# RWKV-7 chunk recurrence: four of the masked per-chunk products merged into shared-stationary matmuls, two operands per instruction

A Trainium2 kernel in raw Bass, reviewed for correctness before it was run.

## The reference

~~~python
import jax
import jax.numpy as jnp
from jax import lax
import numpy as np
D_MODEL = 1024
BATCH = 1
SEQ = 256
DEPTH = 2
DEC_BATCH = 8
DEC_SEQ = 1
PAST_LEN = 2048
PAGE_SIZE = 128
HEAD_SIZE = 64
N_HEADS = D_MODEL // HEAD_SIZE
DECAY_LORA = 64
AAA_LORA = 64
GATE_LORA = 128
CONV_WIDTH = 31
D_FF = ((8 * D_MODEL // 3 + 127) // 128) * 128
N_EXPERTS = 8
TOP_K = 2
D_FF_EXPERT = D_FF // 2
N_RWKV = (DEPTH + 1) // 2
N_CONV = DEPTH // 2
RMS_EPS = 1e-6
LN_EPS = 1e-5
GN_EPS = 64e-5
kernel_name = "rwkv7_conformer_conv_hybrid_adaln_step"
def rms_norm(x, g):
    xf = x.astype(jnp.float32)
    y = xf * lax.rsqrt(jnp.mean(xf * xf, axis=-1, keepdims=True) + RMS_EPS)
    return (y * g.astype(jnp.float32)).astype(x.dtype)
def adaln(c, w, b, n):
    p = jax.nn.silu(c) @ w + b
    return jnp.split(p, n, axis=-1)
def modulate(h, shift, scale):
    return h * (1 + scale[:, None, :]) + shift[:, None, :]
def rwkv7_time_mix(h, shift_prev, s0, mu, w_r, w_k, w_v, w_o, w0, w1, w2, a0, a1, a2,
                   g1, g2, k_k, k_a, r_k, lnx_g, lnx_b):
    B, T, D = h.shape
    f32 = jnp.float32
    h_prev = jnp.concatenate([shift_prev[:, None, :].astype(h.dtype), h[:, :-1]], axis=1)
    xx = h_prev - h
    xr, xw, xk, xv, xa, xg = [h + xx * mu[i] for i in range(6)]
    r = xr @ w_r
    k = xk @ w_k
    v = xv @ w_v
    w_raw = (w0 + jnp.tanh(xw @ w1) @ w2).astype(f32)
    log_decay = -jnp.exp(-jax.nn.softplus(-w_raw) - 0.5)
    a = jax.nn.sigmoid((a0 + (xa @ a1) @ a2).astype(f32))
    g = jax.nn.sigmoid(xg @ g1) @ g2
    def heads(t):
        return t.astype(f32).reshape(B, T, N_HEADS, HEAD_SIZE)
    kk = heads(k * k_k)
    kk = kk / jnp.maximum(jnp.sqrt(jnp.sum(kk * kk, axis=-1, keepdims=True)), 1e-12)
    k_eff = k.astype(f32) * (1 + (a - 1) * k_a.astype(f32))
    rh, kh, vh, ah = heads(r), heads(k_eff), heads(v), heads(a)
    decay = jnp.exp(heads(log_decay))
    def tm(t):
        return jnp.swapaxes(t, 0, 1)
    def step(S, inp):
        r_t, w_t, k_t, v_t, a_t, b_t = inp
        sa = jnp.einsum('bhij,bhj->bhi', S, a_t)
        S = S * w_t[:, :, None, :] + sa[..., None] * b_t[:, :, None, :] + v_t[..., None] * k_t[:, :, None, :]
        y = jnp.einsum('bhij,bhj->bhi', S, r_t)
        return S, y
    s_final, ys = lax.scan(step, s0.astype(f32),
                           (tm(rh), tm(decay), tm(kh), tm(vh), tm(-kk), tm(kk * ah)))
    y = jnp.swapaxes(ys, 0, 1)
    mean = jnp.mean(y, axis=-1, keepdims=True)
    var = jnp.mean(jnp.square(y - mean), axis=-1, keepdims=True)
    yn = ((y - mean) * lax.rsqrt(var + GN_EPS)).reshape(B, T, D) * lnx_g.astype(f32) + lnx_b.astype(f32)
    bonus = (jnp.sum(rh * kh * r_k.astype(f32), axis=-1, keepdims=True) * vh).reshape(B, T, D)
    out = ((yn + bonus).astype(h.dtype) * g) @ w_o
    return out, h[:, -1], s_final.astype(h.dtype)
def conformer_conv(h, buf, pw1_w, pw1_b, dw_w, dw_b, ln_g, ln_b, pw2_w, pw2_b):
    D = h.shape[-1]
    u = h @ pw1_w + pw1_b
    u = u[..., :D] * jax.nn.sigmoid(u[..., D:])
    full = jnp.concatenate([buf.astype(u.dtype), u], axis=1)
    z = lax.conv_general_dilated(full, dw_w[:, None, :].astype(u.dtype), window_strides=(1,),
                                 padding='VALID', dimension_numbers=('NWC', 'WIO', 'NWC'),
                                 feature_group_count=D) + dw_b
    zf = z.astype(jnp.float32)
    mean = jnp.mean(zf, axis=-1, keepdims=True)
    var = jnp.mean(jnp.square(zf - mean), axis=-1, keepdims=True)
    zn = ((zf - mean) * lax.rsqrt(var + LN_EPS) * ln_g.astype(jnp.float32) + ln_b.astype(jnp.float32)).astype(h.dtype)
    out = jax.nn.silu(zn) @ pw2_w + pw2_b
    return out, full[:, -(CONV_WIDTH - 1):, :]
def swiglu(h, w1, w3, w2):
    return (jax.nn.silu(h @ w1) * (h @ w3)) @ w2
def moe_swiglu(h, router_w, router_b, w1, w3, w2):
    logits = (h @ router_w + router_b).astype(jnp.float32)
    top_v, top_i = lax.top_k(logits, TOP_K)
    gates = jax.nn.softmax(top_v, axis=-1)
    combine = jnp.sum(jax.nn.one_hot(top_i, N_EXPERTS, dtype=jnp.float32) * gates[..., None], axis=-2)
    y = jnp.zeros_like(h)
    for e in range(N_EXPERTS):
        y = y + combine[..., e:e + 1].astype(h.dtype) * swiglu(h, w1[e], w3[e], w2[e])
    return y
def run_trunk(x, c, wkv0, shift0, conv0, shared, rw, cv, ffn, moe, fin):
    ada_w, ada_b, norm_mix_g, norm_ffn_g = shared
    wkv_out, shift_out, conv_out = [], [], []
    for i in range(DEPTH):
        j = i // 2
        sh1, sc1, gt1, sh2, sc2, gt2 = adaln(c, ada_w[i], ada_b[i], 6)
        h = modulate(rms_norm(x, norm_mix_g[i]), sh1, sc1)
        if i % 2 == 0:
            o, last, s = rwkv7_time_mix(h, shift0[j], wkv0[j], *[p[j] for p in rw])
            shift_out.append(last)
            wkv_out.append(s)
        else:
            o, buf = conformer_conv(h, conv0[j], *[p[j] for p in cv])
            conv_out.append(buf)
        x = x + gt1[:, None, :] * o
        h = modulate(rms_norm(x, norm_ffn_g[i]), sh2, sc2)
        if i % 2 == 0:
            f = swiglu(h, *[p[j] for p in ffn])
        else:
            f = moe_swiglu(h, *[p[j] for p in moe])
        x = x + gt2[:, None, :] * f
    final_g, final_ada_w, final_ada_b = fin
    sh, sc = adaln(c, final_ada_w, final_ada_b, 2)
    y = modulate(rms_norm(x, final_g), sh, sc)
    return y, jnp.stack(wkv_out), jnp.stack(shift_out), jnp.stack(conv_out)
def setup_inputs(seed: int = 0) -> dict:
    key = jax.random.key(seed)
    keys = jax.random.split(key, 64)
    cnt = [0]
    def nxt():
        cnt[0] += 1
        return keys[cnt[0] - 1]
    def nrm(shape, scale):
        return jax.random.normal(nxt(), shape, jnp.float32) * scale
    def unif(shape, lo, hi):
        return jax.random.uniform(nxt(), shape, jnp.float32, lo, hi)
    D = D_MODEL
    dinv = D ** -0.5
    A, C = N_RWKV, N_CONV
    inp = {}
    inp['x_prompt'] = nrm((BATCH, SEQ, D), 1.0)
    inp['x_sample'] = nrm((DEC_BATCH, DEC_SEQ, D), 1.0)
    inp['state_wkv'] = nrm((A, DEC_BATCH, N_HEADS, HEAD_SIZE, HEAD_SIZE), 0.3)
    inp['state_shift'] = nrm((A, DEC_BATCH, D), 1.0)
    inp['state_conv'] = nrm((C, DEC_BATCH, CONV_WIDTH - 1, D), 0.5)
    inp['c_prompt'] = nrm((BATCH, D), 1.0)
    inp['c_sample'] = nrm((DEC_BATCH, D), 1.0)
    inp['ada_w'] = nrm((DEPTH, D, 6 * D), 0.5 * dinv)
    inp['ada_b'] = nrm((DEPTH, 6 * D), 0.02)
    inp['norm_mix_g'] = 1.0 + nrm((DEPTH, D), 0.05)
    inp['norm_ffn_g'] = 1.0 + nrm((DEPTH, D), 0.05)
    inp['rw_mu'] = unif((A, 6, D), 0.0, 1.0)
    inp['rw_wr'] = nrm((A, D, D), dinv)
    inp['rw_wk'] = nrm((A, D, D), dinv)
    inp['rw_wv'] = nrm((A, D, D), dinv)
    inp['rw_wo'] = nrm((A, D, D), dinv)
    inp['rw_w0'] = unif((A, D), -5.5, -0.5)
    inp['rw_w1'] = nrm((A, D, DECAY_LORA), dinv)
    inp['rw_w2'] = nrm((A, DECAY_LORA, D), 0.1)
    inp['rw_a0'] = nrm((A, D), 0.1)
    inp['rw_a1'] = nrm((A, D, AAA_LORA), dinv)
    inp['rw_a2'] = nrm((A, AAA_LORA, D), 0.5 * AAA_LORA ** -0.5)
    inp['rw_g1'] = nrm((A, D, GATE_LORA), dinv)
    inp['rw_g2'] = nrm((A, GATE_LORA, D), GATE_LORA ** -0.5)
    inp['rw_kk'] = 0.85 + nrm((A, D), 0.05)
    inp['rw_ka'] = 1.0 + nrm((A, D), 0.05)
    inp['rw_rk'] = nrm((A, N_HEADS, HEAD_SIZE), 0.1)
    inp['rw_lnx_g'] = 1.0 + nrm((A, D), 0.05)
    inp['rw_lnx_b'] = nrm((A, D), 0.01)
    inp['cv_pw1_w'] = nrm((C, D, 2 * D), dinv)
    inp['cv_pw1_b'] = nrm((C, 2 * D), 0.01)
    inp['cv_dw_w'] = nrm((C, CONV_WIDTH, D), CONV_WIDTH ** -0.5)
    inp['cv_dw_b'] = nrm((C, D), 0.01)
    inp['cv_ln_g'] = 1.0 + nrm((C, D), 0.05)
    inp['cv_ln_b'] = nrm((C, D), 0.01)
    inp['cv_pw2_w'] = nrm((C, D, D), dinv)
    inp['cv_pw2_b'] = nrm((C, D), 0.01)
    inp['ffn_w1'] = nrm((A, D, D_FF), dinv)
    inp['ffn_w3'] = nrm((A, D, D_FF), dinv)
    inp['ffn_w2'] = nrm((A, D_FF, D), D_FF ** -0.5)
    inp['moe_router_w'] = nrm((C, D, N_EXPERTS), dinv)
    inp['moe_router_b'] = nrm((C, N_EXPERTS), 0.01)
    inp['moe_w1'] = nrm((C, N_EXPERTS, D, D_FF_EXPERT), dinv)
    inp['moe_w3'] = nrm((C, N_EXPERTS, D, D_FF_EXPERT), dinv)
    inp['moe_w2'] = nrm((C, N_EXPERTS, D_FF_EXPERT, D), D_FF_EXPERT ** -0.5)
    inp['final_g'] = 1.0 + nrm((D,), 0.05)
    inp['final_ada_w'] = nrm((D, 2 * D), 0.5 * dinv)
    inp['final_ada_b'] = nrm((2 * D,), 0.02)
    return inp
def reference(x_prompt, x_sample, state_wkv, state_shift, state_conv, c_prompt, c_sample,
              ada_w, ada_b, norm_mix_g, norm_ffn_g,
              rw_mu, rw_wr, rw_wk, rw_wv, rw_wo, rw_w0, rw_w1, rw_w2, rw_a0, rw_a1, rw_a2,
              rw_g1, rw_g2, rw_kk, rw_ka, rw_rk, rw_lnx_g, rw_lnx_b,
              cv_pw1_w, cv_pw1_b, cv_dw_w, cv_dw_b, cv_ln_g, cv_ln_b, cv_pw2_w, cv_pw2_b,
              ffn_w1, ffn_w3, ffn_w2,
              moe_router_w, moe_router_b, moe_w1, moe_w3, moe_w2,
              final_g, final_ada_w, final_ada_b):
    shared = (ada_w, ada_b, norm_mix_g, norm_ffn_g)
    rw = (rw_mu, rw_wr, rw_wk, rw_wv, rw_wo, rw_w0, rw_w1, rw_w2, rw_a0, rw_a1, rw_a2,
          rw_g1, rw_g2, rw_kk, rw_ka, rw_rk, rw_lnx_g, rw_lnx_b)
    cv = (cv_pw1_w, cv_pw1_b, cv_dw_w, cv_dw_b, cv_ln_g, cv_ln_b, cv_pw2_w, cv_pw2_b)
    ffn = (ffn_w1, ffn_w3, ffn_w2)
    moe = (moe_router_w, moe_router_b, moe_w1, moe_w3, moe_w2)
    fin = (final_g, final_ada_w, final_ada_b)
    b = x_prompt.shape[0]
    dt = x_prompt.dtype
    zero_wkv = jnp.zeros((N_RWKV, b, N_HEADS, HEAD_SIZE, HEAD_SIZE), dt)
    zero_shift = jnp.zeros((N_RWKV, b, D_MODEL), dt)
    zero_conv = jnp.zeros((N_CONV, b, CONV_WIDTH - 1, D_MODEL), dt)
    y_prompt, wkv_prompt, shift_prompt, conv_prompt = run_trunk(
        x_prompt, c_prompt, zero_wkv, zero_shift, zero_conv, shared, rw, cv, ffn, moe, fin)
    y_sample, wkv_sample, shift_sample, conv_sample = run_trunk(
        x_sample, c_sample, state_wkv, state_shift, state_conv, shared, rw, cv, ffn, moe, fin)
    return (y_prompt, y_sample, wkv_prompt, shift_prompt, conv_prompt, wkv_sample, shift_sample, conv_sample)
_drawn_inputs = setup_inputs
def setup_inputs(seed=0):
    import zlib
    import numpy as np
    out = dict(_drawn_inputs(seed))
    spreads = {}
    factors = {'rw_lnx_g': 5.383,
     'rw_lnx_b': 23.898,
     'cv_pw1_b': 5.704,
     'cv_dw_b': 8.0,
     'cv_ln_g': 3.858,
     'cv_ln_b': 36.889,
     'cv_pw2_b': 26.127,
     'moe_router_b': 14.717,
     'norm_ffn_g': 2.705}
    for name, (base, spread) in spreads.items():
        noise = np.random.default_rng([zlib.crc32(name.encode()), seed]).standard_normal(out[name].shape)
        drawn = base * np.exp(spread * noise) if base else spread * noise
        out[name] = jnp.asarray(drawn.astype(out[name].dtype))
    for name, factor in factors.items():
        out[name] = (out[name] * factor).astype(out[name].dtype)
    return out
~~~

## The kernel before

This version passed the check below.

Parts that the change does not touch are left out, as marked.

~~~python
from contextlib import ExitStack
import concourse.bass as bass
from concourse import mybir
F32 = mybir.dt.float32
I32 = mybir.dt.int32
ALU = mybir.AluOpType
ACT = mybir.ActivationFunctionType
AX = mybir.AxisListType.X
D = 1024
NB = D // 128
SEQ = 256
NS = 8
T = SEQ + NS
NC = 1 + NS
C = 64
NCH = SEQ // C
CW = 31
TAPS = 15
NV = 5
NF = 22
NE = 8
FE = 11
CAP = 96
NJ = NE + (2 * T) // CAP
BIG = 4096.0
RMS_EPS, LN_EPS, GN_EPS = 1e-6, 1e-5, 64e-5
DECAY = -0.6065306597126334
# ... lines 28 to 33 left out
NPAR = _n
SLOT = 2048
MSLOT = 3 * D
def plan_stream():
    plan = []
    for n, key in enumerate([("ada", n) for n in range(12)] + [("rkv", n) for n in range(12)]
                            + [("ada", n) for n in range(12, 56)] + [("g2", 0)] + [("wo", n) for n in range(4)]):
        plan.append((key, D if key[0] == "g2" else SLOT, n % 4))
    first = len(plan)
    order = list(range(4, 12)) + list(range(4))
    then = [("up", n) for n in range(NF)] + [("down", n) for n in range(2 * NB)]
    for n, key in enumerate(then):
        plan.append((key, FE * 128 if key[0] == "down" else SLOT, order[n % 12]))
    late = [s for s in (order[(len(then) + n) % 12] for n in range(12)) if s < 8]
    plan += [(("pw1", n), SLOT, late[n]) for n in range(8)]
    plan += [(("pw2", n), SLOT, 8 + n) for n in range(4)]
    return plan, first
def build(nc, io):
    ctx = ExitStack()
    with ctx:
        arena = ctx.enter_context(nc.sbuf_tensor("arena", [128, 53184], F32))
        top = [0]
        def at(off, *shape):
# ... lines 57 to 62 left out
            if len(shape) == 3:
                v = v.rearrange("p (a b c) -> p a b c", a=shape[0], b=shape[1])
            return v
        def keep(*shape):
            n = 1
# ... lines 68 to 70 left out
            top[0] += n
            return v
        x = keep(NB, T)
        h = keep(NB, T + 1)
# ... lines 75 to 78 left out
        bdones = keep(128)
        m_su = keep(128)
        m_iu = keep(C)
        m_p = keep(128)
        m_pt = keep(128)
        m_32t = keep(128)
        m_64t = keep(128)
        scanm = keep(T)
        scr = keep(NB, T)
        rstd = keep(T)
        rtmp = keep(T)
        gain = keep(NB, NC)
        cin = at(top[0], NB, NC)
        smt = keep(2, NB, NS)
        eps = keep(4)
        csil = keep(NB, 32)
        fold = keep(NC)
        tg = keep(T)
        arow = keep(2, 512)
        id64 = keep(C)
        tri = keep(128)
        iota_e = keep(NE)
        eidx = keep(16)
        shb = keep(NB, NC)
        shf = keep(NB, NS)
        rwt = keep(NB, NE)
        rbr = keep(NE)
        tset = keep(2)
        base = top[0]
        ring1 = [at(base + SLOT * n, SLOT) for n in range(4)]
        rw = base + 4 * SLOT
        rt, vt, att, btt, ktt = (at(rw + 2112 * n, NB, T) for n in range(5))
        ck = rw + 5 * 2112
        assert ck + 2112 * 3 >= base + 12 * SLOT
        xx = at(ck, NB, T)
        xi = [at(ck + 2112 * (1 + n), NB, T) for n in range(2)]
        lw = at(ck + 2112 * 3, NB, T)
        cum = at(ck + 2112 * 4, NB, T)
        ex = at(ck + 2112 * 5, NB, T)
        tmp = at(ck + 2112 * 6, NB, T)
        lo1 = at(ck + 2112 * 7, NB, 256)
        lo2 = at(ck + 2112 * 7 + 2048, D)
        st = [at(ck + C * NB * n, NB, C) for n in range(26)]
        p_, pt_, m32, m64, pp_, ppt, p4_, p4t, tt_, ww_, xst, sast = st[:12]
        uu, nt, qbt, qkt, btm, ktm, vtm = (st[12 + 2 * n:14 + 2 * n] for n in range(7))
        s0st = at(ck + 1024 * 18, NB, C)
        sp0 = ck + 1024 * 19
        smp = at(sp0, 6 * NB, NS)
        sst = [at(sp0 + 384 + 512 * n, NS, C) for n in range(2)]
        sq1, sq2, sq3 = (at(sp0 + 384 + 1024 + 512 * n, NS, C) for n in range(3))
        ecl = at(sp0 + 384 + 2560, NB, NCH)
        assert sp0 + 384 + 2560 + 32 <= 53184
        yy = h[:, :, 1:T + 1]
        bonus = scr
        oo, scr2 = (at(ck + 2112 * n, NB, T) for n in (4, 5))
        gg = at(ck + C * NB * 26, NB, T)
        hsum = at(ck + C * NB * 26 + 2112, NB, 16)
# ... lines 136 to 150 left out
        NDG = (NF * T - 2 * T) // C
# ... lines 152 to 182 left out
        jobi = ctx.enter_context(nc.sbuf_tensor("jobi", [1, 8], I32))
        bank = [ctx.enter_context(nc.psum_tensor(f"bank{n}", [128, 512], F32)) for n in range(8)]
        SEMS = """czero slots consts masks c_in csil par_in x_in lora_in shift_in conv_in router_in ada_mm ada_row ada_tr ada_ev
# ... lines 186 to 191 left out
            scat_ev curr curg x_job diff ediff joblist y_out shift_o wkv_o conv_o shb_ready table dve_chain
            pool_chain""".split()
        sems = {name: ctx.enter_context(nc.semaphore(name)) for name in SEMS}
        S = sems.__getitem__
        slot_in = [ctx.enter_context(nc.semaphore(f"slot_in{n}")) for n in range(12)]
        mslot_in = [ctx.enter_context(nc.semaphore(f"mslot_in{n}")) for n in range(FE)]
        cfull = [ctx.enter_context(nc.semaphore(f"chunk_bank_full{n}")) for n in range(4)]
        pfull = [ctx.enter_context(nc.semaphore(f"out_bank_full{n}")) for n in range(2)]
        pfree = [ctx.enter_context(nc.semaphore(f"out_bank_free{n}")) for n in range(2)]
        def wait(eng, name, val):
            if not (isinstance(val, int) and val <= 0):
                eng.wait_ge(sems[name], val)
        plan, n_first = plan_stream()
        piece_of, occupant, used = {}, {}, [0] * 12
        before = []
        for key, w, s in plan:
            used[s] += 1
            before.append(occupant.get(s))
            occupant[s] = key
            ring = ring1 if len(before) <= n_first else ring2
            piece_of[key] = (ring[s][:, 0:w], s, 16 * used[s])
        def pc(name, b, n=1):
            o = PCOL[name] + b
            return par[:, o:o + n]
        HEAD = """M MT X- sample_b P2 P2T SA- tile QBT sample_a P4 U2 P4T Y- S- NT P8 U3 QKT U4 Btm sample_b
            T4 tile W Ktm sample_a U5 tile T5 tile W2 Vtm tile U6""".split()
        STEPS, n_tile, n_sa, n_sb = [], 6, 0, 0
        for c in range(NCH):
            for nm in HEAD:
                if nm == "tile":
                    STEPS.append(("ada", n_tile))
                    n_tile += 1
                elif nm == "sample_a":
                    STEPS.append((nm, n_sa))
                    n_sa += 1
                elif nm == "sample_b":
                    if n_sb < n_sa:
                        STEPS.append((nm, n_sb))
                        n_sb += 1
                elif nm[-1] != "-":
                    STEPS.append(("prod", c, nm))
                elif c:
                    STEPS.append(("prod", c - 1, nm[:-1]))
        STEPS += [("sample_b", n_sb), ("prod", NCH - 1, "X"), ("ada", n_tile), ("prod", NCH - 1, "SA"), ("ada", n_tile + 1),
                  ("g2",), ("prod", NCH - 1, "Y"), ("prod", NCH - 1, "S"), ("ada", 28)]
        GORD = [st_[1:] for st_ in STEPS if st_[0] == "prod"]
        GK = {key: k for k, key in enumerate(GORD)}
        LAST = {"M": "P", "MT": "M64", "S": "S0"}
        def gbank(c, nm):
            k = GK[c, nm]
            return bank[2 + k % 4], k % 4, k // 4 + 1
        def gfree(c, nm):
            k = GK[c, nm] - 4
            if k < 0:
                return None
            c, nm = GORD[k]
            return "e_" + LAST.get(nm, nm), c + 1 + (nm == "S")
        PORD = []
        for nm, k in (("lw1", 1), ("la1", 1), ("lg1", 1), ("w", NB), ("a", NB), ("k", NB), ("r", 4), ("kks", NB), ("r", NB),
                      ("v", 4), ("bon", NB), ("v", NB), ("smp", 3 * NB), ("g2", NB), ("gnm", NB), ("gnb", NB), ("wo", NB),
                      ("up", NF), ("down", NB), ("pw1", NB), ("pw2", NB)):
            PORD += [(nm, n) for n in range(k) if (nm, n) not in PORD]
        PK = {key: k for k, key in enumerate(PORD)}
        def pbank(key):
            k = PK[key]
            return bank[k % 2], k % 2, k // 2 + 1
        def pwait_full(eng, key):
            eng.wait_ge(pfull[pbank(key)[1]], pbank(key)[2])
        def pwait_taken(eng, key):
            eng.wait_ge(pfree[pbank(key)[1]], pbank(key)[2])
        def consumed(eng, key):
            kind, n = key
            if kind == "ada":
                eng.wait_ge(S("ada_mm"), n + 1)
            elif kind == "rkv":
                pwait_full(eng, ("krv"[n // 4], 2 * (n % 4) + 1))
            elif kind in ("wo", "pw2"):
                pwait_full(eng, (kind, 2 * n + 1))
            elif kind == "g2":
                pwait_full(eng, ("g2", NB - 1))
            elif kind == "up":
                eng.wait_ge(S("ff_up"), n + 1)
            elif kind == "pw1":
                eng.wait_ge(S("glu_mm"), n + 1)
            elif kind == "down":
                pwait_full(eng, ("down", n // 2))
        DIAGS = sorted({CW * m for m in range(NB - NV)} | {q for q in range(NDG, CW * (NB - NV), NDG)})
        TAPS_V = [(0, w) for w in range(CW + 1)]
        for n in range(1, NV, 2):
            TAPS_V += [(n + q, w) for w in range(CW) for q in range(2)]
        TAP_AT = {t: k for k, t in enumerate(TAPS_V)}
        SCAT = (7, 2, 3, 6)
        DOWN = (2, 3, 6)
        TOK = [(t * (T // 3), (t + 1) * (T // 3)) for t in range(3)]
        block = ctx.enter_context(nc.Block())
        @block.sync
        def _(sp):
            sp.dma_start(cin[:, :, :], io["c"]).then_inc(S("c_in"), 16)
            for n, (key, w, s) in enumerate(plan):
                if before[n]:
                    consumed(sp, before[n])
                if n == n_first:
                    sp.wait_ge(cfull[gbank(NCH - 1, "S")[1]], gbank(NCH - 1, "S")[2])
                dst, _, _ = piece_of[key]
                src = io[key[0]] if key[0] == "g2" else io[key[0]][key[1]]
                sp.dma_start(dst, src).then_inc(slot_in[s], 16)
                if n == 1:
                    sp.dma_start(par, io["par"]).then_inc(S("par_in"), 16)
# ... lines 300 to 305 left out
                if key == ("up", 8):
                    pwait_taken(sp, ("wo", NB - 1))
                    sp.dma_start(cbuf[:, :, 0:CW - 1], io["conv"]).then_inc(S("conv_in"), 16)
                    sp.dma_start(rwt[:, :, :], io["rw"]).then_inc(S("router_in"), 16)
                    sp.dma_start(rbr[0:1, :], io["rb"]).then_inc(S("router_in"), 16)
            last = {s: key for key, w, s in plan}
# ... lines 312 to 345 left out
        def _(pe):
            def arrived(key):
                dst, s, v = piece_of[key]
                pe.wait_ge(slot_in[s], v)
                return dst
            def pstart(key):
                b, i, u = pbank(key)
                if u > 1:
                    pe.wait_ge(pfree[i], u - 1)
                return b
            def pdone(key, ins):
                ins.then_inc(pfull[pbank(key)[1]], 1)
            def folded(m):
                pe.wait_ge(S("ada_row"), m + 1)
                wait(pe, "ada_ev", m)
                for j in range(4):
                    o = (m % 2) * 4 * NC + j * NC
                    for g in range(4):
                        c = j * 128 + 32 * g
                        ins = pe.matmul(bank[7][32 * g:32 * g + 32, o:o + NC], arow[:, m % 2, c:c + 32], fold,
                                        start=True, stop=True)
                ins.then_inc(S("ada_tr"), 1)
            def ada(n):
# ... lines 369 to 384 left out
            def squares(i):
                return lambda k: pe.wait_ge(S("square"), NB * (i - 1) + k + 1)
            def modulated(i):
                def ready(k):
                    pe.wait_ge(S("hadd"), NB * (i - 1) + k + 1)
                    if k == 0:
                        pe.wait_ge(S("hsamp"), i)
                return ready
            def dense(nm, keyf, rhs, blocks=range(NB), ready=None):
                for n in blocks:
# ... lines 395 to 401 left out
            def heads_sum(nm, src):
                for n in range(NB):
                    b = pstart((nm, n))
                    pdone((nm, n), pe.matmul(b[:, 0:T], bdones, src[:, n, :], start=True, stop=True))
            pe.wait_ge(S("csil"), 1)
            ada(0)
# ... lines 408 to 416 left out
            for q, (nm, lo, hi) in enumerate((("lw1", 0, 64), ("la1", 64, 128), ("lg1", 128, 256))):
                b = pstart((nm, 0))
                pe.wait_ge(S("xi"), q + 1)
                o = b[64:128, 0:T] if nm == "la1" else b[0:hi - lo, 0:T]
                for k in range(NB):
                    ins = pe.matmul(o, lo1[:, k, lo:hi], xi[q % 2][:, k, :], start=(k == 0), stop=(k == NB - 1))
                pdone((nm, 0), ins)
            for q, nm in enumerate("wa"):
                pwait_taken(pe, (("lw1", 0), ("la1", 0))[q])
                for n in range(NB):
                    b = pstart((nm, n))
                    pdone((nm, n), pe.matmul(b[:, 0:T], lo2[64 * q:64 * q + 64, n * 128:(n + 1) * 128],
                                             ex[64 * q:64 * q + 64, 0, :], start=True, stop=True))
            pe.wait_ge(S("xi"), 4)
            dense("k", lambda m: ("rkv", m), lambda k: xi[1][:, k, :])
            pe.wait_ge(S("xi"), 5)
            dense("r", lambda m: ("rkv", 4 + m), lambda k: xi[0][:, k, :], range(4))
            pe.wait_ge(S("masks"), 1)
            pe.wait_ge(S("kk_sq"), 1)
            heads_sum("kks", scr)
            dense("r", lambda m: ("rkv", 4 + m), lambda k: xi[0][:, k, :], range(4, NB))
            pe.wait_ge(S("xi"), 6)
            dense("v", lambda m: ("rkv", 8 + m), lambda k: xi[1][:, k, :], range(4))
            pe.wait_ge(S("rk_prod"), 1)
            heads_sum("bon", tmp)
            dense("v", lambda m: ("rkv", 8 + m), lambda k: xi[1][:, k, :], range(4, NB))
            NEED = {
                "P2": ("PT", "P"), "P2T": ("PT", "P"), "U2": ("U1", "P2"), "P4": ("P2", "P2T"), "P4T": ("P2", "P2T"),
                "U3": ("U2", "P4"), "P8": ("P4", "P4T"), "U4": ("U3", "P8"), "T4": ("U4",), "W": ("M32", "T4"),
                "U5": ("U4", "W"), "T5": ("U5",), "W2": ("M64", "T5"), "U6": ("U5", "W2"), "X": ("NT", "S0", "Vtm"),
                "SA": ("U6", "X"), "Y": ("SA", "QBT", "QKT", "Vtm"), "S": ("Btm", "Ktm", "SA", "Vtm")}
            def tiles(c, nm):
                i = c % 2
                a, b, k, r = (v[:, :, C * c:C * c + C] for v in (btt, att, ktt, rt))
                return {
                    "M": [(a, b)], "MT": [(b, a)], "NT": [(k, a)], "QBT": [(b, r)], "QKT": [(k, r)],
                    "P2": [(pt_, p_)], "P2T": [(p_, pt_)], "U2": [(pp_, uu[i])], "P4": [(ppt, pp_)],
                    "P4T": [(pp_, ppt)], "U3": [(p4_, uu[i])], "P8": [(p4t, p4_)], "U4": [(pp_, uu[i])],
                    "W": [(m32, tt_)], "U5": [(ww_, uu[i])], "W2": [(m64, tt_)], "U6": [(ww_, uu[i])],
                    "X": [(a, s0st), (nt[i], vtm[i])], "SA": [(uu[i], xst)],
                    "Y": [(s0st, r), (sast, qbt[i]), (vtm[i], qkt[i])], "S": [(btm[i], sast), (ktm[i], vtm[i])]}[nm]
            def turned(c, nm):
                b, k, v = (v[:, :, C * c:C * c + C] for v in (att, ktt, vt))
                return {"Btm": b, "Ktm": k, "Vtm": v, "T4": uu[c % 2], "T5": uu[c % 2]}.get(nm)
            def prod(c, nm):
                b, i, u = gbank(c, nm)
                fr = gfree(c, nm)
                if fr:
                    pe.wait_ge(S(fr[0]), fr[1])
                if (c, nm) == (0, "Vtm"):
                    pwait_taken(pe, ("v", NB - 1))
                    pwait_taken(pe, ("v", NB - 2))
                if (c, nm) == (0, "M"):
                    pe.wait_ge(S("e_S0"), 1)
                for o_ in NEED.get(nm, ()):
                    pe.wait_ge(S("e_" + o_), c + 1)
                turn = turned(c, nm)
                pairs = [] if turn is not None else tiles(c, nm)
                for hp in range(NB):
                    for q in range(2):
                        p = slice(64 * q, 64 * q + 64)
                        o = b[p, C * hp:C * hp + C]
                        if turn is not None:
                            ins = pe.matmul(o, turn[p, hp, :], ident[p, p], start=True, stop=True)
                        for z, (l, r) in enumerate(pairs):
                            ins = pe.matmul(o, l[p, hp, :], r[p, hp, :], start=(z == 0), stop=(z == len(pairs) - 1))
                ins.then_inc(cfull[i], 1)
            for step in STEPS:
                if step[0] == "prod":
                    prod(step[1], step[2])
                elif step[0] == "g2":
                    w = arrived(("g2", 0))
                    for n in range(NB):
                        b = pstart(("g2", n))
                        pdone(("g2", n), pe.matmul(b[:, 0:T], w[:, n * 128:(n + 1) * 128], tg, start=True, stop=True))
                elif step[0] == "ada":
                    ada(step[1])
                elif step[0] == "sample_a":
                    hp = step[1]
                    for z in range(2):
                        b = pstart(("smp", 3 * hp + z))
                        pe.wait_ge(S("s_terms"), 2 * hp + z + 1)
                        pdone(("smp", 3 * hp + z), pe.matmul(b[:, :], bdones, (sq1, sq2)[z].rearrange("p a b -> p (a b)"),
                                                             start=True, stop=True))
                else:
                    hp = step[1]
                    b = pstart(("smp", 3 * hp + 2))
                    pe.wait_ge(S("s_read"), hp + 1)
                    pdone(("smp", 3 * hp + 2), pe.matmul(b[:, :], bdones, sq3.rearrange("p a b -> p (a b)"),
                                                         start=True, stop=True))
            pe.wait_ge(S("e_Y"), NCH)
            pe.wait_ge(S("s_fold"), NB)
# ... lines 509 to 515 left out
            for n in range(NB):
                b = pstart(("gnb", n))
                pdone(("gnb", n), pe.matmul(b[:, 0:T], hrep[0:16, n, :], gsd[0:16, :], start=True, stop=True))
            dense("wo", lambda m: ("wo", m), lambda k: oo[:, k, :], ready=lambda k: pe.wait_ge(S("gn_out"), k + 1))
            channel_sum(scr, squares(2))
# ... lines 521 to 546 left out
            def taps(m):
# ... lines 548 to 551 left out
                for w in range(0, CW, 2):
                    for s, r in ((0, 0), (1, 1), (1, 0), (0, 1)):
# ... lines 554 to 557 left out
                        if need not in done:
                            pe.wait_ge(S("diag"), need)
                            done.add(need)
                        p = slice(64 * r, 64 * r + 64)
                        ins = pe.matmul(bank[2 + 4 * (m % 2) + r][64 * s:64 * s + 64, 0:SEQ], diag[p, q % NDG, :],
                                        upad[p, NV + m, w + s:w + s + SEQ], start=(w == 0), stop=(w + s >= CW - 2))
                ins.then_inc(S("conv_mm"), 1)
            def fold_taps(m):
# ... lines 566 to 568 left out
                for r in range(2):
                    ins = pe.matmul(bank[4 + m % 2][64 * r:64 * r + 64, 0:SEQ], id64, zr[:, m % 2, r, :],
                                    start=True, stop=True)
                ins.then_inc(S("conv_fold"), 1)
            taps(0)
# ... lines 574 to 578 left out
            def convolved(k):
                if k < NV:
                    pe.wait_ge(S("tap"), TAP_AT[k, CW - 1 if k else CW] + 1)
                else:
                    pe.wait_ge(S("conv_ev"), k - NV + 1)
            channel_sum(zz, convolved, [0, 1, 2] + list(range(NV, NB)) + [3, 4])
            channel_sum(scr, lambda k: pe.wait_ge(S("ln_square"), k + 1))
            dense("pw2", lambda m: ("pw2", m), lambda k: zz[:, k, :], ready=lambda k: pe.wait_ge(S("z_ready"), k + 1))
# ... lines 587 to 591 left out
            for t, (a, b_) in enumerate(TOK):
                o = bank[0][0:b_ - a, 16 * t:16 * t + NE]
                for k in range(NB):
                    if t == 0:
                        ready(k)
                    pe.matmul(o, h[:, k, 1 + a:1 + b_], rwt[:, k, :], start=(k == 0), stop=False)
                ins = pe.matmul(o, ones[0:1, 0:b_ - a], rbr[0:1, :], start=False, stop=True)
            ins.then_inc(S("logits"), 1)
            for t, (a, b_) in enumerate(TOK):
# ... lines 601 to 608 left out
            for t, (a, b_) in enumerate(TOK):
                o = bank[0][0:b_ - a, 64 + 16 * t:64 + 16 * t + NE]
                for t2 in range(t):
                    pe.matmul(o, ones[0:T // 3, 0:b_ - a], msk[0:T // 3, t2, :], start=(t2 == 0), stop=False)
                pe.matmul(o, tri[0:b_ - a, 0:b_ - a], msk[0:b_ - a, t, :], start=(t == 0), stop=True)
            for t, (a, b_) in enumerate(TOK):
                ins = pe.matmul(bank[0][:, 128:128 + NE], ones[0:b_ - a, :], msk[0:b_ - a, t, :], start=(t == 0),
# ... lines 616 to 640 left out
            def turned_selection(j):
# ... lines 642 to 649 left out
                ins.then_inc(S("sel_t"), 1)
            def scatter(j, half):
                if half:
                    pe.wait_ge(S("scat_ev"), j * NB + 4)
# ... lines 654 to 696 left out
        def _(act):
            A = act.activation
# ... lines 699 to 704 left out
            def ada(n):
# ... lines 706 to 709 left out
                A(arow[:, n % 2, :], bank[6][:, :], ACT.Copy).then_inc(S("ada_row"), 1)
            def norm(i, sums, shift, dst, after=None):
                if i == 5:
                    act.wait_ge(S("x_new"), 1)
# ... lines 714 to 727 left out
            def root(i, sums):
                act.wait_ge(S("norm_sum"), sums)
                A(rtmp, bank[5 if i == 1 else 7][:, 128:128 + T], ACT.Sqrt, bias=eps[:, 0:1], scale=1.0 / D)\
                    .then_inc(S("norm_root"), 1)
            def shifted(i, shift, dst):
                for k in range(NB):
                    act.wait_ge(S("hmul"), (i - 1) * NB + k + 1)
# ... lines 735 to 782 left out
            COPY = {"P2": pp_, "P2T": ppt, "P4": p4_, "P4T": p4t, "P8": pp_, "Btm": btm, "Ktm": ktm, "Vtm": vtm,
                    "T4": tt_, "T5": tt_, "W": ww_, "W2": ww_, "X": xst, "SA": sast}
            for step in STEPS:
# ... lines 786 to 794 left out
                elif step[0] == "prod":
                    _, c, nm = step
                    if nm in COPY or nm == "Y":
                        b, i, u = gbank(c, nm)
                        act.wait_ge(cfull[i], u)
                        dst = yy[:, :, C * c:C * c + C] if nm == "Y" else COPY[nm]
                        dst = dst[c % 2] if isinstance(dst, list) else dst
                        A(dst[:, :, :], b.rearrange("p (a b) -> p a b", a=NB), ACT.Copy).then_inc(S("e_" + nm), 1)
            act.wait_ge(S("e_S0"), NCH + 1)
            act.dma_start(io["wkv_out"], s0st[:, :, :]).then_inc(S("wkv_o"), 16)
# ... lines 805 to 866 left out
            def job(j):
                for f in range(FE):
                    act.wait_ge(S("w13"), j * FE + f + 1)
                    if f >= 2:
                        act.wait_ge(S("hev"), j * FE + f - 1)
                    else:
                        wait(act, "hev", j * FE + f - 1)
                    A(silm[:, f % 2, :], bank[f % 2][:, 0:CAP], ACT.Silu).then_inc(S("sil"), 1)
# ... lines 875 to 895 left out
        def _(dve):
# ... lines 897 to 901 left out
            TT, TS, STT = dve.tensor_tensor, dve.tensor_scalar, dve.scalar_tensor_tensor
            def bc(v, n):
                return v.unsqueeze(2).to_broadcast([v.shape[0], v.shape[1], n])
            def mid(v, n):
                return v.unsqueeze(1).to_broadcast([v.shape[0], n, v.shape[1]])
            def ada(n):
                if n:
# ... lines 909 to 913 left out
            adab = par[:, PCOL["ada_b"]:PCOL["ada_b"] + 112]
            def norm(i, shift, scale, g, dst, wide):
                dve.wait_ge(S("ada_ev"), 4 if i == 1 else 28)
                link(STT(gain[:, :, :], mod[:, scale:scale + NB, :], 1.0, bc(g, NC), ALU.add, ALU.mult))
                link(TT(smt[:, 0, :, :], x[:, :, SEQ:T], gain[:, :, 1:NC], ALU.mult))
# ... lines 919 to 921 left out
                for k in range(NB):
                    STT(dst(k)[:, 0:SEQ], x[:, k, 0:SEQ], gain[:, k, 0:1], rstd[:, 0:SEQ], ALU.mult, ALU.mult)\
                        .then_inc(S("hmul"), 1)
                    if k == 0:
                        ins = TT(smt[:, 1, :, :], smt[:, 0, :, :], mid(rstd[:, SEQ:T], NB), ALU.mult)
                        ins.then_inc(S("hscaled"), 1)
                    if k == 1:
                        dve.wait_ge(S("hscaled"), i)
                        TT(wide, smt[:, 1, :, :], mod[:, shift:shift + NB, 1:NC], ALU.add).then_inc(S("hsamp"), 1)
            def residual(b, n, gate, done, bias=None):
                g0, gs = mod[:, gate + n, 0:1], mod[:, gate + n, 1:NC]
                if bias is None:
                    STT(x[:, n, 0:SEQ], b[:, 0:SEQ], g0, x[:, n, 0:SEQ], ALU.mult, ALU.add)
                    link(TT(smt[:, 0, n, :], b[:, SEQ:T], gs, ALU.mult))
                else:
                    TS(scr[:, n, 0:SEQ], b[:, 0:SEQ], bias, g0, ALU.add, ALU.mult)
                    link(STT(smt[:, 0, n, :], b[:, SEQ:T], bias, gs, ALU.add, ALU.mult))
                    TT(x[:, n, 0:SEQ], scr[:, n, 0:SEQ], x[:, n, 0:SEQ], ALU.add)
                done(TT(x[:, n, SEQ:T], smt[:, 0, n, :], x[:, n, SEQ:T], ALU.add))
            def taken(key):
                return lambda ins: ins.then_inc(pfree[pbank(key)[1]], 1)
            dve.memset(csil[:, :, :], 0.0).then_inc(S("czero"), 1)
            dve.wait_ge(S("consts"), 1)
# ... lines 945 to 983 left out
            pwait_taken(dve, ("k", NB - 2))
            link(TT(btt[:, :, :], ktt[:, :, :], bc(pc("kk", 0, NB), T), ALU.mult))
            TT(scr[:, :, :], btt[:, :, :], btt[:, :, :], ALU.mult).then_inc(S("kk_sq"), 1)
            mixture(5, 3, ("k", NB - 1))
            dve.wait_ge(S("xi"), 6)
            link(TS(xx[:, :, :], att[:, :, :], -1.0, None, ALU.add))
            link(TT(xx[:, :, :], xx[:, :, :], bc(pc("ka", 0, NB), T), ALU.mult))
            link(STT(ktt[:, :, :], xx[:, :, :], 1.0, ktt[:, :, :], ALU.add, ALU.mult))
            pwait_taken(dve, ("kks", NB - 1))
            pwait_taken(dve, ("kks", NB - 2))
            link(TS(tmp[:, :, :], tmp[:, :, :], 1e-12, None, ALU.max))
            link(dve.reciprocal(tmp[:, :, :], tmp[:, :, :]))
            link(STT(btt[:, :, :], btt[:, :, :], -1.0, tmp[:, :, :], ALU.mult, ALU.mult))
            link(STT(att[:, :, :], btt[:, :, :], -1.0, att[:, :, :], ALU.mult, ALU.mult))
            pwait_taken(dve, ("r", NB - 1))
            pwait_taken(dve, ("r", NB - 2))
            link(TT(tmp[:, :, :], rt[:, :, :], ktt[:, :, :], ALU.mult))
            TT(tmp[:, :, :], tmp[:, :, :], bc(pc("rk", 0, NB), T), ALU.mult).then_inc(S("rk_prod"), 1)
            dve.wait_ge(S("expc"), 3)
            for k, v in enumerate((rt, ex, ktt, None, btt, att)):
                if v is not None:
                    ins = dve.tensor_copy(smp[:, k * NB:(k + 1) * NB, :], v[:, :, SEQ:T])
            link(ins)
            TT(rt[:, :, :], rt[:, :, :], ex[:, :, :], ALU.mult)
            TT(btt[:, :, :], btt[:, :, :], lw[:, :, :], ALU.mult)
            TT(att[:, :, :], att[:, :, :], cum[:, :, :], ALU.mult)
            TT(ktt[:, :, :], ktt[:, :, :], cum[:, :, :], ALU.mult)
            for c in range(NCH):
                dve.tensor_copy(ecl[:, :, c:c + 1], ex[:, :, C * c + C - 1:C * c + C])
            dve.memset(s0st[:, :, :], 0.0).then_inc(S("e_S0"), 1)
            pwait_taken(dve, ("v", NB - 1))
            pwait_taken(dve, ("v", NB - 2))
            dve.tensor_copy(smp[:, 3 * NB:4 * NB, :], vt[:, :, SEQ:T]).then_inc(S("zeros"), 1)
            link(TT(bonus[:, :, :], scr[:, :, :], vt[:, :, :], ALU.mult))
            TT(bonus[:, :, :], bonus[:, :, :], bc(pc("lnx_b", 0, NB), T), ALU.add)
            MASK = {"M": [(p_, m_p, "P")], "MT": [(pt_, m_pt, "PT"), (m32, m_32t, "M32"), (m64, m_64t, "M64")],
                    "NT": [(nt, m_su, "NT")], "QBT": [(qbt, m_iu, "QBT")], "QKT": [(qkt, m_iu, "QKT")]}
            for step in STEPS:
                if step[0] == "ada":
                    ada(step[1])
                elif step[0] == "sample_b":
                    hp = step[1]
                    key = ("smp", 3 * hp + 2)
                    pwait_full(dve, key)
                    v = TT(sq3[:, :, :], pbank(key)[0].rearrange("p (a b) -> p a b", a=NS), mid(id64, NS), ALU.mult)
                    taken(key)(v)
                    pwait_taken(dve, key)
                    dve.tensor_reduce(yy[:, hp, SEQ:T], sq3[:, :, :], AX, ALU.add).then_inc(S("s_fold"), 1)
                elif step[0] == "prod":
                    _, c, nm = step
                    b, i, u = gbank(c, nm)
                    bv = b.rearrange("p (a b) -> p a b", a=NB)
                    if nm in MASK:
                        dve.wait_ge(cfull[i], u)
                        for dst, m, name in MASK[nm]:
                            dst = dst[c % 2] if isinstance(dst, list) else dst
                            TT(dst[:, :, :], bv, mid(m[:, 0:C], NB), ALU.mult).then_inc(S("e_" + name), 1)
                        if nm == "MT":
                            dve.wait_ge(S("e_PT"), c + 1)
                            TT(uu[c % 2][:, :, :], pt_[:, :, :], mid(id64, NB), ALU.add).then_inc(S("e_U1"), 1)
                    elif nm[0] == "U":
                        dve.wait_ge(S("e_U" + str(int(nm[1]) - 1)), c + 1)
                        dve.wait_ge(cfull[i], u)
                        TT(uu[c % 2][:, :, :], bv, uu[c % 2][:, :, :], ALU.add).then_inc(S("e_" + nm), 1)
                    elif nm == "S":
                        dve.wait_ge(cfull[i], u)
                        link(TT(s0st[:, :, :], bv, s0st[:, :, :], ALU.add))
                        TT(s0st[:, :, :], s0st[:, :, :], ecl[:, :, c:c + 1].to_broadcast([128, NB, C]), ALU.mult)\
                            .then_inc(S("e_S0"), 1)
                        dve.wait_ge(S("e_S0"), c + 2)
            dve.wait_ge(S("e_Y"), NCH)
            dve.wait_ge(S("s_fold"), NB)
            dve.wait_ge(S("ada_ev"), 28)
            for n in range(NB):
                pwait_full(dve, ("gnm", n))
                taken(("gnm", n))(STT(yy[:, n, :], pbank(("gnm", n))[0][:, 0:T], -1.0 / C, yy[:, n, :],
                                      ALU.mult, ALU.add))
            dve.wait_ge(S("gn_root"), 1)
            dve.reciprocal(gsd[0:16, :], gsd[0:16, :]).then_inc(S("gn_rstd"), 1)
            for n in range(NB + 2):
                if n < NB:
                    pwait_full(dve, ("gnb", n))
# ... lines 1066 to 1101 left out
            def convolve(upto):
                for k in range(done[0], upto):
                    n, w = taps[k]
                    z = zodd if n == 0 and w % 2 else zz[:, n, 0:SEQ]
                    if w == 0:
                        pwait_taken(dve, ("pw1", n))
                        ins = TS(z, upad[:, n, 0:SEQ], dwp[:, n, 0:1], pc("dw_b", n), ALU.mult, ALU.add)
                    elif n == 0 and w == 1:
                        ins = TS(z, upad[:, n, 1:1 + SEQ], dwp[:, n, 1:2], None, ALU.mult)
                    elif n == 0 and w == CW:
                        dve.wait_ge(S("tap"), TAP_AT[n, w - 1] + 1)
                        ins = TT(zz[:, n, 0:SEQ], zz[:, n, 0:SEQ], zodd, ALU.add)
                    else:
                        dve.wait_ge(S("tap"), TAP_AT[n, w - (1 if n else 2)] + 1)
                        ins = STT(z, upad[:, n, w:w + SEQ], dwp[:, n, w:w + 1], z, ALU.mult, ALU.add)
                    ins.then_inc(S("tap"), 1)
# ... lines 1118 to 1154 left out
            def best(src, m, oh):
                link(dve.tensor_reduce(m, src[:, :, :], AX, ALU.max))
                link(TT(sc1[:, :, :], src[:, :, :], bc(m, NE), ALU.is_equal))
                link(TT(sc1[:, :, :], sc1[:, :, :], mid(iota_e, 3), ALU.mult))
                link(dve.tensor_reduce(cur[:, 0:3], sc1[:, :, :], AX, ALU.max))
                link(TT(oh[:, :, :], sc1[:, :, :], bc(cur[:, 0:3], NE), ALU.is_equal))
# ... lines 1161 to 1207 left out
            def job(j):
# ... lines 1209 to 1222 left out
                for half in range(2):
                    for g in range(4):
                        n = 2 * g + half
                        dve.wait_ge(S("scat"), j * NB + 4 * half + g + 1)
                        b = bank[SCAT[g]]
                        STT(x[:, n, 0:SEQ], b[:, 0:SEQ], mod[:, 88 + n, 0:1], x[:, n, 0:SEQ], ALU.mult, ALU.add)
# ... lines 1229 to 1242 left out
        def _(pool):
# ... lines 1244 to 1248 left out
            AS = pool.affine_select
# ... lines 1250 to 1290 left out
            pool.iota(eidx, pattern=[[0, 2], [1, NE]], base=0, channel_multiplier=0,
                      allow_small_or_imprecise_dtypes=True).then_inc(S("masks"), 1)
            pool.wait_ge(S("masks"), 1)
            pool.wait_ge(S("zeros"), 1)
# ... lines 1295 to 1394 left out
_OUTS = {"y": (128, NB, T), "shift_out": (128, NB, NC), "wkv_out": (128, NB, C), "state_out": (NB, 128, NS, C),
         "convp": (128, NB, CW - 1), "convs": (128, NB * NS, CW - 1)}
def kernel(**inputs):
# ... lines 1398 to 1402 left out
    io = {k: nc.dram_tensor("in_" + k, a.shape, mybir.dt.from_np(a.dtype), kind="ExternalInput").ap()
          for k, a in arrays.items()}
    io.update({k: nc.dram_tensor("out_" + k, s, F32, kind="ExternalOutput").ap() for k, s in _OUTS.items()})
# ... lines 1406 to 1417 left out
~~~

## The change

The chunked prompt recurrence computes five masked products per chunk, and four of them come in pairs that use one stationary operand. The change streams two moving operands behind one stationary load through a strided view, `r_and_a`. It produces `MQ0`/`MQ1` in place of `MT` and `QBT`, and `KQ0`/`KQ1` in place of `NT` and `QKT`, with four head pairs per PSUM bank. The vector engine then masks each half-bank into the same destination tiles as before, so the PE issues half as many matmuls for these products.

~~~diff
--- before.py
+++ after.py
@@ -107,8 +107,9 @@
         base = top[0]
         ring1 = [at(base + SLOT * n, SLOT) for n in range(4)]
         rw = base + 4 * SLOT
         rt, vt, att, btt, ktt = (at(rw + 2112 * n, NB, T) for n in range(5))
+        r_and_a = at(rw, 2, 2 * NB, T)
         ck = rw + 5 * 2112
         assert ck + 2112 * 3 >= base + 12 * SLOT
         xx = at(ck, NB, T)
         xi = [at(ck + 2112 * (1 + n), NB, T) for n in range(2)]
@@ -212,9 +213,9 @@
             piece_of[key] = (ring[s][:, 0:w], s, 16 * used[s])
         def pc(name, b, n=1):
             o = PCOL[name] + b
             return par[:, o:o + n]
-        HEAD = """M MT X- sample_b P2 P2T SA- tile QBT sample_a P4 U2 P4T Y- S- NT P8 U3 QKT U4 Btm sample_b
+        HEAD = """M MQ0 MQ1 X- sample_b P2 P2T SA- tile sample_a P4 U2 P4T Y- S- KQ0 P8 U3 KQ1 U4 Btm sample_b
             T4 tile W Ktm sample_a U5 tile T5 tile W2 Vtm tile U6""".split()
         STEPS, n_tile, n_sa, n_sb = [], 6, 0, 0
         for c in range(NCH):
             for nm in HEAD:
@@ -235,17 +236,19 @@
         STEPS += [("sample_b", n_sb), ("prod", NCH - 1, "X"), ("ada", n_tile), ("prod", NCH - 1, "SA"), ("ada", n_tile + 1),
                   ("g2",), ("prod", NCH - 1, "Y"), ("prod", NCH - 1, "S"), ("ada", 28)]
         GORD = [st_[1:] for st_ in STEPS if st_[0] == "prod"]
         GK = {key: k for k, key in enumerate(GORD)}
-        LAST = {"M": "P", "MT": "M64", "S": "S0"}
+        LAST = {"M": "P", "S": "S0"}
         def gbank(c, nm):
             k = GK[c, nm]
             return bank[2 + k % 4], k % 4, k // 4 + 1
         def gfree(c, nm):
             k = GK[c, nm] - 4
             if k < 0:
                 return None
             c, nm = GORD[k]
+            if nm[:2] in ("MQ", "KQ"):
+                return ("e_QBT" if nm[0] == "M" else "e_QKT"), 2 * c + int(nm[2]) + 1
             return "e_" + LAST.get(nm, nm), c + 1 + (nm == "S")
         PORD = []
         for nm, k in (("lw1", 1), ("la1", 1), ("lg1", 1), ("w", NB), ("a", NB), ("k", NB), ("r", 4), ("kks", NB), ("r", NB),
                       ("v", 4), ("bon", NB), ("v", NB), ("smp", 3 * NB), ("g2", NB), ("gnm", NB), ("gnb", NB), ("wo", NB),
@@ -448,9 +451,9 @@
             def tiles(c, nm):
                 i = c % 2
                 a, b, k, r = (v[:, :, C * c:C * c + C] for v in (btt, att, ktt, rt))
                 return {
-                    "M": [(a, b)], "MT": [(b, a)], "NT": [(k, a)], "QBT": [(b, r)], "QKT": [(k, r)],
+                    "M": [(a, b)],
                     "P2": [(pt_, p_)], "P2T": [(p_, pt_)], "U2": [(pp_, uu[i])], "P4": [(ppt, pp_)],
                     "P4T": [(pp_, ppt)], "U3": [(p4_, uu[i])], "P8": [(p4t, p4_)], "U4": [(pp_, uu[i])],
                     "W": [(m32, tt_)], "U5": [(ww_, uu[i])], "W2": [(m64, tt_)], "U6": [(ww_, uu[i])],
                     "X": [(a, s0st), (nt[i], vtm[i])], "SA": [(uu[i], xst)],
@@ -468,9 +471,18 @@
                     pwait_taken(pe, ("v", NB - 2))
                 if (c, nm) == (0, "M"):
                     pe.wait_ge(S("e_S0"), 1)
                 for o_ in NEED.get(nm, ()):
-                    pe.wait_ge(S("e_" + o_), c + 1)
+                    pe.wait_ge(S("e_" + o_), (c + 1) * (2 if o_ in ("QBT", "QKT") else 1))
+                if nm[:2] in ("MQ", "KQ"):
+                    for hp in range(4 * int(nm[2]), 4 * int(nm[2]) + 4):
+                        for q in range(2):
+                            p = slice(64 * q, 64 * q + 64)
+                            o = b[p, 128 * (hp % 4):128 * (hp % 4) + 128].rearrange("p (s c) -> p s c", s=2)
+                            ins = pe.matmul(o, (btt if nm[0] == "M" else ktt)[p, hp, C * c:C * c + C],
+                                            r_and_a[p, :, hp, C * c:C * c + C], start=True, stop=True)
+                    ins.then_inc(cfull[i], 1)
+                    return
                 turn = turned(c, nm)
                 pairs = [] if turn is not None else tiles(c, nm)
                 for hp in range(NB):
                     for q in range(2):
@@ -1015,10 +1027,10 @@
             pwait_taken(dve, ("v", NB - 2))
             dve.tensor_copy(smp[:, 3 * NB:4 * NB, :], vt[:, :, SEQ:T]).then_inc(S("zeros"), 1)
             link(TT(bonus[:, :, :], scr[:, :, :], vt[:, :, :], ALU.mult))
             TT(bonus[:, :, :], bonus[:, :, :], bc(pc("lnx_b", 0, NB), T), ALU.add)
-            MASK = {"M": [(p_, m_p, "P")], "MT": [(pt_, m_pt, "PT"), (m32, m_32t, "M32"), (m64, m_64t, "M64")],
-                    "NT": [(nt, m_su, "NT")], "QBT": [(qbt, m_iu, "QBT")], "QKT": [(qkt, m_iu, "QKT")]}
+            MASK = {"M": [(p_, m_p, "P")]}
+            HALF = {"MQ": [(pt_, m_pt, "PT"), (m32, m_32t, "M32"), (m64, m_64t, "M64")], "KQ": [(nt, m_su, "NT")]}
             for step in STEPS:
                 if step[0] == "ada":
                     ada(step[1])
                 elif step[0] == "sample_b":
@@ -1037,9 +1049,22 @@
                         dve.wait_ge(cfull[i], u)
                         for dst, m, name in MASK[nm]:
                             dst = dst[c % 2] if isinstance(dst, list) else dst
                             TT(dst[:, :, :], bv, mid(m[:, 0:C], NB), ALU.mult).then_inc(S("e_" + name), 1)
-                        if nm == "MT":
+                    elif nm[:2] in HALF:
+                        half = int(nm[2])
+                        hs = slice(4 * half, 4 * half + 4)
+                        by_pair = b.rearrange("p (n s c) -> p n s c", n=4, s=2)
+                        dve.wait_ge(cfull[i], u)
+                        for dst, m, name in HALF[nm[:2]]:
+                            dst = dst[c % 2] if isinstance(dst, list) else dst
+                            ins = TT(dst[:, hs, :], by_pair[:, :, 1, :], mid(m[:, 0:C], 4), ALU.mult)
+                            if half:
+                                ins.then_inc(S("e_" + name), 1)
+                        dst, name = (qbt, "QBT") if nm[0] == "M" else (qkt, "QKT")
+                        TT(dst[c % 2][:, hs, :], by_pair[:, :, 0, :], mid(m_iu[:, 0:C], 4), ALU.mult)\
+                            .then_inc(S("e_" + name), 1)
+                        if nm == "MQ1":
                             dve.wait_ge(S("e_PT"), c + 1)
                             TT(uu[c % 2][:, :, :], pt_[:, :, :], mid(id64, NB), ALU.add).then_inc(S("e_U1"), 1)
                     elif nm[0] == "U":
                         dve.wait_ge(S("e_U" + str(int(nm[1]) - 1)), c + 1)
~~~

## The check

The check is the build for the chip, then a run in the instruction-level simulator with its race detector on. The run must end, and the outputs must be finite and agree with the reference within bounds. The ways it can end:

A. it passes
B. a data race: two accesses to the same memory (SBUF, PSUM or DRAM) that nothing orders, a PSUM bank conflict among them
C. a semaphore race: a wait that different increments can meet, or an increment or clear that is not ordered with a wait and can change what the wait sees
D. deadlock or hang: instructions wait on each other for ever, whether the build finds the cycle, the simulator stops, or the run times out
E. NaN or inf turns up in an output or on the way
F. wrong values: finite, but they differ from the reference by more than the check allows
G. a read of memory that was never written or still holds another tile's data, or an access out of bounds
H. the build refuses the kernel: no space, an operand or instruction that the hardware rules do not allow, or a check of the builder such as low-precision accumulation
I. the chip stops the program with an error

## The review, before the run

**Operand identity (least trusted).** The old table binds `a, b, k, r` to `(btt, att, ktt, rt)`, so `a` is `btt` and `b` is `att`. The vector code agrees. `STT(btt..., -1.0, tmp...)` makes `btt` equal to -kk, and `STT(att..., btt, -1.0, att...)` makes `att` equal to kk·a. The copy into `smp` lists `(rt, ex, ktt, None, btt, att)`, which is r, w, k, v, a, b.

The old products were `MT=(b,a)`, `QBT=(b,r)`, `NT=(k,a)` and `QKT=(k,r)`. The shared stationary for M must therefore be `att`, and the second moving operand must be `btt`.

The new code uses `btt if nm[0] == "M" else ktt` as stationary. `at(rw, 2, 2 * NB, T)` puts plane 1 at rw + 16·264 = rw + 4224, which is tile 2, `att`. The results are:
- PT/M32/M64 receive a_s·b_t instead of b_s·a_t. This is M again under the transposed mask.
- QBT receives a_s·r_t instead of b_s·r_t.
- NT receives k_s·b_t instead of k_s·a_t.
- Only QKT is right.

**Numerics of that error.** `btt` and `rt` carry decay, while `att` and `ktt` carry inverse decay, accumulated per 64-token chunk. With w0 up to -0.5, the fastest channel of a typical head decays about 0.22 per step, or e^14 per chunk; the worst head is near e^16.
- Wrong NT scales as e^(-cum_s-cum_t), up to about e^28. With k≈0.45, b≈0.06 and v≈0.85, chunk 0 gives SA near 1e11, and about 1e12 in the worst head.
- Wrong M64 scales as 0.008·e^14, about 1e4. The carried state is about 0.08·SA, so later chunks multiply SA by 1e3 to 1e4.
- After four chunks SA is about 1e20 to 1e24, and `Y` is about half of that.

Group norm needs the square of `yy`. Any value above 1.8e19 overflows fp32. A per-head reduction whose matrix holds zeros (the shape of `hsum`, [128, NB, 16]) then forms 0·inf, which is NaN. If the magnitudes stay lower, the result is finite and grossly wrong in `y` and `wkv_out`.

**PSUM banks.** Each chunk still has the same number of products, so `gbank` rotation is consistent. `gfree` maps MQ/KQ to `e_QBT`/`e_QKT` at 2c+half+1. The QBT/QKT mask is the last DVE read of each bank and increments once per half. Safe.

**Semaphore counts.** `e_PT`, `e_M32`, `e_M64` and `e_NT` increment only `if half`, once per chunk, which matches c+1. QBT/QKT increment twice, which matches `(c + 1) * (2 if o_ in ("QBT", "QKT") else 1)`. The half-0 writes precede the incrementing instruction in DVE order, the pattern `e_S0` already relies on. Safe.

**Tile reuse.** `pt_`, `m32` and `m64` are rewritten only after `cfull` of the next MQ0, which follows P2, P2T, W and W2 in PE order. `nt`, `qbt` and `qkt` alternate by c%2, and their readers for c-2 are earlier. `U1` waits on `e_PT` after both halves. Safe.

**Deadlock.** MQ0/MQ1 need only free banks. P2 needs `e_PT` from MQ1, which precedes it. X, SA, Y and S depend on earlier steps. DVE and ACT follow STEPS order. No cycle found.

**Shapes and build.** Moving `[64, 2, 64]` matches output `[64, (2 64)]`, 128 columns inside one bank. `by_pair` is 4·2·64 = 512 columns. The view spans 4·2112 columns, inside the arena. Every merged matmul is `start=True, stop=True`, so no accumulation group is split. All rows read are initialised before `e_S0`.

The synchronisation closes; the operands do not. The remaining doubt is overflow against large finite error. Sixteen heads and four compounding chunks favour overflow.

Chances: A 1%, B 2%, C 1%, D 2%, E 58%, F 32%, G 2%, H 1%, I 1%.

Forecast: E

## The result

The version produced NaN or inf.

~~~text
NonfiniteError: dt.float32@arena_set+2113:[[53184, 128], [1, 264]]_acted has 344 nonfinite elements, 1.0179924242424243%
~~~

## The repair

A later version passed the same check. Against the failing version:

~~~diff
--- before.py
+++ after.py
@@ -102,19 +102,19 @@
         shb = keep(NB, NC)
         shf = keep(NB, NS)
         rwt = keep(NB, NE)
         rbr = keep(NE)
         tset = keep(2)
         base = top[0]
         ring1 = [at(base + SLOT * n, SLOT) for n in range(4)]
         rw = base + 4 * SLOT
         rt, vt, att, btt, ktt = (at(rw + 2112 * n, NB, T) for n in range(5))
-        r_and_a = at(rw, 2, 2 * NB, T)
+        r_and_a = at(rw, 2, 3 * NB, T)
         ck = rw + 5 * 2112
         assert ck + 2112 * 3 >= base + 12 * SLOT
         xx = at(ck, NB, T)
         xi = [at(ck + 2112 * (1 + n), NB, T) for n in range(2)]
         lw = at(ck + 2112 * 3, NB, T)
         cum = at(ck + 2112 * 4, NB, T)
         ex = at(ck + 2112 * 5, NB, T)
         tmp = at(ck + 2112 * 6, NB, T)
         lo1 = at(ck + 2112 * 7, NB, 256)
@@ -472,19 +472,19 @@
                 if (c, nm) == (0, "M"):
                     pe.wait_ge(S("e_S0"), 1)
                 for o_ in NEED.get(nm, ()):
                     pe.wait_ge(S("e_" + o_), (c + 1) * (2 if o_ in ("QBT", "QKT") else 1))
                 if nm[:2] in ("MQ", "KQ"):
                     for hp in range(4 * int(nm[2]), 4 * int(nm[2]) + 4):
                         for q in range(2):
                             p = slice(64 * q, 64 * q + 64)
                             o = b[p, 128 * (hp % 4):128 * (hp % 4) + 128].rearrange("p (s c) -> p s c", s=2)
-                            ins = pe.matmul(o, (btt if nm[0] == "M" else ktt)[p, hp, C * c:C * c + C],
+                            ins = pe.matmul(o, (att if nm[0] == "M" else ktt)[p, hp, C * c:C * c + C],
                                             r_and_a[p, :, hp, C * c:C * c + C], start=True, stop=True)
                     ins.then_inc(cfull[i], 1)
                     return
                 turn = turned(c, nm)
                 pairs = [] if turn is not None else tiles(c, nm)
                 for hp in range(NB):
                     for q in range(2):
                         p = slice(64 * q, 64 * q + 64)
                         o = b[p, C * hp:C * hp + C]
~~~

## Which parts matter

Each of these was run through the same check:

- only the part of the repair at lines 111 to 111 (from `r_and_a = at(rw, 2, 2 * NB, T)`) of the failing version: gave wrong values ("output 0 (1, 256, 1024): relative error 1.001e+00 (under 2e-2 is asked for); farthest at (0, 238, 993): -5.883827209472656 for 5.869579315185547 / output 1 (8, 1, 1024): relative error 3.009e-06 (under 2e-2 is asked for); farthest at (7, 0, 662): -2.1082465648651123 for -2.1082701683044434 / output 2 (1, 1, 16, 64, 64): relative error 1.822e+04 (under 2e-2 is asked for); farthest at (0, 0, 0, 63, 16): 704443.1875 for 1.550126314163208")
- only the part of the repair at lines 481 to 481 (from `ins = pe.matmul(o, (btt if nm[0] == "M" else ktt)[p, hp, C * c:C * c +`) of the failing version: produced NaN or inf ("NonfiniteError: bank3 has 35 nonfinite elements, 0.05340576171875%")

## Why

**The fault.** The merged products read the wrong operands in two places, both visible in the changed lines.

The first is the view `r_and_a = at(rw, 2, 2 * NB, T)`. Tiles `rt, vt, att, btt, ktt` sit 2112 columns apart, and NB·T = 8·264 = 2112. Plane 1 therefore starts 16·264 = 4224 columns after `rw`, which is tile 2, `att`. The old table bound `a` to `btt`, so the second moving operand had to be tile 3, at 6336.

The second is the stationary `(btt if nm[0] == "M" else ktt)`. The old entries `"MT": [(b, a)]` and `"QBT": [(b, r)]` share `b`, which is `att`.

Since a matmul gives the stationary's transpose times the moving operand, the failing version computes:
- for PT, M32 and M64: `btt`·`att`, which is the M product again under the transposed masks, in place of `att`·`btt`;
- for QBT: `btt`·`rt` in place of `att`·`rt`;
- for NT: `ktt`·`att` in place of `ktt`·`btt`;
- for QKT: `ktt`·`rt`, as before.

**How the message arises.** `rt` and `btt` are scaled by `ex` and `lw`; `att` and `ktt` by `cum`. The code that fills these factors is left out. Read as decay and inverse decay, each correct pair cancels, so entries under the mask stay bounded. NT from `ktt`·`att` has two growing factors, and PT keeps growing entries. These feed X, SA, Y and the carried state.

The message names arena offset 2113 with 264 columns. `x` takes 2112 columns and `h` follows, so 2113 is `yy[:, 0, :]`, head pair 0. The `Y` copies write 64 columns of all eight blocks, a different pattern, so the suffix `_acted` is read here as a later activation over one block. 344 of 128·264 = 33792 elements is the 1.018% reported. The likely activation is the squaring in group norm: a finite value above about 1.8e19 overflows fp32 when squared. That line is left out, so this step is inferred.

**The repair.** Changing `2 * NB` to `3 * NB` puts plane 1 on `btt`, which corrects NT. Changing `btt` to `att` corrects QBT. PT, M32 and M64 need both. The longer view reaches past tile 4, but only the first NB blocks of each plane are indexed.

The runs of parts decide:
- Line 111 alone gave finite but wrong values: output 0 off by 1.001e+00, output 2 by 1.822e+04. Here PT is `btt`·`btt` and QBT is still wrong. Output 1, `y_sample`, agreed to 3.009e-06.
- Line 481 alone still gave nonfinite values, now "bank3 has 35 nonfinite elements". Here PT is `att`·`att` and NT is still `ktt`·`att`.

So the non-finite result goes with the wrong plane, and the wrong stationary is a second fault that is enough to fail the check by itself. Both lines are needed, and together they cure the fault, since the values then agree with the reference. The rest of the change (`gfree`, the doubled QBT/QKT counts, the half-bank masks) is untouched by the repair.

**Not settled.** No run shows which chunk grew first, which of PT, M32, M64 or NT contributed most, or which product filled `bank3`.

## On a chip

It would do harm on a chip: the instructions are legal and multiply the wrong tiles, so `y_prompt` and `wkv_prompt` would be wrong, with or without inf. This rests on the code and on the Trainium skill, page "TensorE: Matmul & The Clock Gate", which states that a matmul gives the stationary's transpose times the moving operand, accumulated in FP32. Whether the same elements overflow on a chip was not run.

## The review in hindsight

The review named both faults and the letter. The deciding step was to turn the view into an address: "plane 1 at rw + 16·264 = rw + 4224, which is tile 2, `att`", set against the old pairs, from which it concluded "The shared stationary for M must therefore be `att`".

It then estimated growth and set the threshold "Any value above 1.8e19 overflows fp32", which led it to E over F. The report on `yy` block 0 fits that threshold. Its figures for SA were estimates, and no run prints them.

One detail differs. It expected the per-head reduction that follows to form "0·inf, which is NaN"; the report instead names `yy` block 0, and if the activation meant is the inferred squaring, the tool stopped before that reduction.

It put the growth in chunk 0 on the wrong NT, which the wrong plane alone spoils, but did not say outright that the wrong plane was the part carrying the overflow. The runs of parts show that: with only the plane corrected, the result was finite and wrong.

The counts, bank reuse and tile reuse it closed as safe were left unchanged by the passing version.

## What to carry to other kernels

When a change replaces named operands by a strided view over neighbouring tiles, multiply out the stride and name the tile each plane lands on. When matmuls are merged behind one stationary, write the old (stationary, moving) pairs beside the new ones and match each product, because short local names such as `a` and `b` may be bound to tiles whose names suggest otherwise. Check each operand separately: here either error alone failed the check, one with non-finite values and the other with finite wrong ones.
